# A change to a kernel

A Trainium2 kernel in raw Bass. Each change is traced through the code before it is run; then its result is given, and at the end why.

## The inputs

From the reference program:

~~~python
D_MODEL = 1024
BATCH = 1
SEQ = 512
DEPTH = 2
A_WIDTH = 512
A_GROUPS = 8
A_CHUNK = 128
B_HEADS = 8
B_NOPE = 64
B_ROPE = 32
B_VDIM = 64
B_QK = B_NOPE + B_ROPE
B_Q_LORA = 384
B_KV_LORA = 256
Q_BLOCK = 128
ROPE_BASE = 10000.0
C_HEADS = 8
C_DK = 64
C_DV = 64
C_CONV = 4
C_CHUNK = 64
C_QKV = C_HEADS * (2 * C_DK + C_DV)
C_Z = C_HEADS * C_DV
N_BRANCH = 3
BRANCH_WIDTH = 512
D_FF = 4 * D_MODEL
EPS = 1e-6
SPLIT_SIZES = (A_WIDTH, A_WIDTH, B_Q_LORA, B_KV_LORA, B_ROPE, C_QKV, C_Z, C_HEADS, C_HEADS, N_BRANCH * D_MODEL)
D_IN = 2 * A_WIDTH + B_Q_LORA + B_KV_LORA + B_ROPE + C_QKV + C_Z + 2 * C_HEADS + N_BRANCH * D_MODEL
kernel_name = "hybrid_gated_gmlp_mla_deltanet"
_drawn_inputs = setup_inputs
def setup_inputs(seed: int = 0) -> dict:
    key = jax.random.key(seed)
    ks = jax.random.split(key, 24)
    f32 = jnp.float32
    def nrm(k, shape, scale):
        return jax.random.normal(k, shape, f32) * scale
    def gain(k, shape):
        return 1.0 + 0.02 * jax.random.normal(k, shape, f32)
    x = jax.random.normal(ks[0], (BATCH, SEQ, D_MODEL), f32)
    offset = jax.random.randint(ks[1], (BATCH, 1), 0, 4096, dtype=jnp.int32)
    positions = offset + jnp.arange(SEQ, dtype=jnp.int32)[None, :]
    dt = jnp.exp(jax.random.uniform(ks[15], (DEPTH, C_HEADS), f32) * (jnp.log(0.1) - jnp.log(0.001)) + jnp.log(0.001))
    return {
        "x": x,
        "positions": positions,
        "norm1_g": gain(ks[2], (DEPTH, D_MODEL)),
        "w_in": nrm(ks[3], (DEPTH, D_MODEL, D_IN), D_MODEL ** -0.5),
        "sgu_norm_g": gain(ks[4], (DEPTH, A_WIDTH)),
        "w_spatial": nrm(ks[5], (DEPTH, A_GROUPS, A_CHUNK, A_CHUNK), A_CHUNK ** -0.5),
        "b_spatial": gain(ks[6], (DEPTH, A_GROUPS, A_CHUNK)),
        "q_lat_norm_g": gain(ks[7], (DEPTH, B_Q_LORA)),
        "w_q_up": nrm(ks[8], (DEPTH, B_Q_LORA, B_HEADS * B_QK), B_Q_LORA ** -0.5),
        "kv_lat_norm_g": gain(ks[9], (DEPTH, B_KV_LORA)),
        "w_kv_up": nrm(ks[10], (DEPTH, B_KV_LORA, B_HEADS * (B_NOPE + B_VDIM)), B_KV_LORA ** -0.5),
        "q_norm_g": gain(ks[11], (DEPTH, B_QK)),
        "k_norm_g": gain(ks[12], (DEPTH, B_QK)),
        "conv_w": nrm(ks[13], (DEPTH, C_CONV, C_QKV), C_CONV ** -0.5),
        "a_log": jnp.log(jax.random.uniform(ks[14], (DEPTH, C_HEADS), f32, 1.0, 16.0)),
        "dt_bias": dt + jnp.log(-jnp.expm1(-dt)),
        "o_norm_g": gain(ks[16], (DEPTH, C_DV)),
        "w_branch": nrm(ks[17], (DEPTH, N_BRANCH, BRANCH_WIDTH, D_MODEL), BRANCH_WIDTH ** -0.5),
        "w_out": nrm(ks[18], (DEPTH, D_MODEL, D_MODEL), D_MODEL ** -0.5),
        "norm2_g": gain(ks[19], (DEPTH, D_MODEL)),
        "w_ff1": nrm(ks[20], (DEPTH, D_MODEL, D_FF), D_MODEL ** -0.5),
        "w_ff2": nrm(ks[21], (DEPTH, D_FF, D_MODEL), D_FF ** -0.5),
    }
def setup_inputs(seed=0):
    import zlib
    import numpy as np
    out = dict(_drawn_inputs(seed))
    spreads = {}
    factors = {'norm1_g': 2.69,
     'sgu_norm_g': 8.0,
     'b_spatial': 6.48,
     'q_lat_norm_g': 8.0,
     'kv_lat_norm_g': 8.0,
     'q_norm_g': 8.0,
     'k_norm_g': 8.0,
     'o_norm_g': 6.561}
    for name, (base, spread) in spreads.items():
        noise = np.random.default_rng([zlib.crc32(name.encode()), seed]).standard_normal(out[name].shape)
        drawn = base * np.exp(spread * noise) if base else spread * noise
        out[name] = __import__('jax').numpy.asarray(drawn.astype(out[name].dtype))
    for name, factor in factors.items():
        out[name] = (out[name] * factor).astype(out[name].dtype)
    return out
~~~

## The kernel

This version passes the check below. Parts that the changes do not touch are left out, as marked.

~~~python
from contextlib import ExitStack
import numpy as np
import concourse.bass as bass
from concourse import mybir
F32 = mybir.dt.float32
F32R = mybir.dt.float32r
I32 = mybir.dt.int32
BF16 = mybir.dt.bfloat16
ALU = mybir.AluOpType
ACT = mybir.ActivationFunctionType
AX = mybir.AxisListType
P = 128
DEPTH = 2
SEQ = 512
D = 1024
TT = SEQ // P
KD = D // P
A_WIDTH, A_GROUPS = 512, 8
HEADS = 8
PAIRS = HEADS // 2
NOPE, ROPE, VDIM = 64, 32, 64
QK = NOPE + ROPE
Q_LORA, KV_LORA = 384, 256
CHUNK, CDIM = 64, 64
# ... lines 25 to 28 left out
ROPE_BASE = 10000.0
# ... lines 30 to 37 left out
C_B = C_Z + 512
# ... lines 39 to 45 stand in the diff
    + [("lat", j) for j in range(5)] + [("z", j) for j in range(4)] + [("av", j) for j in range(3)]
# ... lines 47 to 69 left out
RAW, RING = 2, 4
FF0 = UNIT_NO[("ff1", 0)]
assert U % RING == 0 and FF0 % RING == 0
CST = {}
# ... lines 74 to 76 left out
    CST[_name] = (_at, _at + _n)
    _at += _n
NCST = _at
NCST_F32 = CST["pair"][0]
LOW, STACK = 32, 32 + HEADS
PRM = {}
# ... lines 83 to 85 left out
    PRM[_name] = (_at, _at + _n)
    _at += _n
NPRM = _at
ROUND = 1.5 * 2.0 ** 23
TWO_PI = (6.28125, 8117 * 2.0 ** -22, 2 * np.pi - 6.28125 - 8117 * 2.0 ** -22)
ROPE_STEPS = 16
class Steps:
    def __init__(self):
        self.n = 0
    def next(self):
        self.n += 1
        return self.n
# ... lines 98 to 121 left out
def hybrid_trunk(nc, stream, params, x, positions, constants, out):
    with ExitStack() as ctx:
        def sb(name, shape, dt=F32):
            return ctx.enter_context(nc.sbuf_tensor(name, shape, dt))
        def sem(name):
            return ctx.enter_context(nc.semaphore(name))
        hHi, hLo = sb("hHi", [P, KD, SEQ], F32R), sb("hLo", [P, KD, SEQ], F32R)
        wraw = sb("wraw", [P, RAW, UCOLS])
        wHi, wLo = sb("wHi", [P, RING, UCOLS], F32R), sb("wLo", [P, RING, UCOLS], F32R)
        cst, prm = sb("cst", [P, NCST_F32]), sb("prm", [P, NPRM])
        identr, inclr = sb("identr", [P, P], F32R), sb("inclr", [P, CHUNK], F32R)
        identb, causalb = sb("identb", [P, P], BF16), sb("causalb", [P, P], BF16)
        headr, pairr = sb("headr", [P, HEADS, P], F32R), sb("pairr", [P, 2, PAIRS, P], F32R)
        posi, posf = sb("posi", [P, TT], I32), sb("posf", [P, TT])
        trig = sb("trig", [P, 2, TT, ROPE // 2])
        epsb, epsb64, lnscale = sb("epsb", [P, 1]), sb("epsb64", [P, 1]), sb("lnscale", [P, 1])
# ... lines 138 to 143 stand in the diff
        rowmax, negmax = sb("rowmax", [P, 2]), sb("negmax", [P, 2])
        psums, pinv = sb("psums", [P, 2, HEADS]), sb("pinv", [P, 2, HEADS])
# ... lines 146 to 151 left out
        selin = at(32, "selin", [STACK, (PAIRS + HEADS) * P])
# ... lines 153 to 156 left out
        sg, gy = at(96, "sg", tile2), at(100, "gy", tile2)
# ... lines 158 to 160 left out
        gtok, gone = at(68, "gtok", [P, TT, STACK]), at(69, "gone", [P, 2, TT, HEADS])
        lnkq, abc, late = at(70, "lnkq", [P, 2, TT, HEADS]), at(71, "abc", [P, 3, TT, HEADS]), at(75, "late", [P, TT, HEADS])
        absplit = at(72, "absplit", [P, 3, TT, STACK], F32R)
        xrow, arow, krT = at(88, "xrow", [P, SEQ]), at(90, "arow", [P, SEQ]), at(92, "krT", [ROPE, SEQ])
        bsplit, rowsr = at(64, "bsplit", [STACK, SEQ], F32R), at(66, "rowsr", [P, TT, 2, CHUNK], F32R)
# ... lines 166 to 184 left out
        biasr = at(88, "biasr", [STACK, P], F32R)
# ... lines 186 to 190 left out
        def c(name, i=0, n=None, parts=P):
            a, b = CST[name]
            return cst[0:parts, a + i * (n or 0):(a + (i + 1) * n if n else b)]
        def p(name, i=None, parts=P):
            a, b = PRM[name]
# ... lines 196 to 202 stand in the diff
        unit_high = sem("unit_high")
        split_begun = sem("split_begun")
        unit_split, unit_done = sem("unit_split"), sem("unit_done")
        x_stored, prm_loaded, x_loaded = sem("x_stored"), sem("prm_loaded"), sem("x_loaded")
        h_lo, x_copied, sq_ready = sem("h_lo"), sem("x_copied"), sem("sq_ready")
        acc_step, stat_summed, rl_done, rstd_ready = sem("acc_step"), sem("stat_summed"), sem("rl_done"), sem("rstd_ready")
# ... lines 209 to 249 left out
        vector_step, scalar_step = sem("vector_step"), sem("scalar_step")
        bank_read = [sem(f"bank_read{bank}") for bank in range(2)]
        per = PerLayer
# ... lines 253 to 260 left out
        def _(sp):
            def load_unit(n, slot):
                sp.dma_start(wraw[:, slot], stream[bass.ds(n, 1)].rearrange("a p n -> p (a n)")
                             ).then_inc(raw_loaded[slot], 16)
# ... lines 265 to 272 stand in the diff
                    sp.wait_ge(unit_split, n + slot - RAW + 1)
                    load_unit(n + slot, slot)
        @block.gpsimd
        def _(pool):
            def split(slot, loads, done_before):
                raw = slot % RAW
                pool.wait_ge(raw_loaded[raw], 16 * loads)
                pool.sem_inc(split_begun, 1)
                nc.gpsimd.tensor_scalar(wHi[:, slot], wraw[:, raw], 1.0, 0.0, ALU.mult, ALU.add).then_inc(unit_high, 1)
                pool.wait_ge(unit_high, done_before + 1)
                nc.gpsimd.tensor_tensor(wLo[:, slot], wraw[:, raw], wHi[:, slot].bitcast(F32),
                                        ALU.subtract).then_inc(unit_split, 1)
            for slot in range(RING):
                split(slot, slot // RAW + 1, slot)
            with pool.Fori(1, DEPTH * U // RING) as turn:
                n = turn * RING
                for slot in range(RING):
                    pool.wait_ge(unit_done, n + slot - RING + 1)
# ... lines 291 to 297 stand in the diff
                    return ps[:, 2 + n]
# ... lines 299 to 303 left out
                def turn_x():
                    for d in range(KD):
# ... lines 306 to 312 left out
                            last = nc.tensor.transpose(sums_bank(d)[:, t * P:(t + 1) * P], xin[:, t, d * P:(d + 1) * P], ident)
# ... lines 314 to 319 stand in the diff
                    slot = unit % RING
                    pe.wait_ge(unit_split, layer * per.unit_split + done)
                    for dd in range(4):
# ... lines 323 to 331 left out
                        for i in range(2):
                            k, w = 2 * kk + i, i * 512 + dd * P
                            last = passes(sums_bank(d), (wHi, wLo), np.s_[:, slot, w:w + P], (fHi[b], fLo[b]), np.s_[:, k], k == 0, k == 7)
# ... lines 335 to 344 left out
                def project(tile, steps=range(KD)):
                    n, u = TILE_NO[tile], UNIT_NO[tile]
                    if steps[0] == 0:
                        if n >= 2:
                            pe.wait_ge(bank_read[n % 2], layer * per.bank_read + n // 2)
                        pe.wait_ge(unit_split, layer * per.unit_split + u + 1)
                    slot = u % RING
                    for k in steps:
                        if n == 0:
                            pe.wait_ge(h_lo, layer * per.h_lo + k + 1)
                        last = passes(bank_of(n), (wHi, wLo), np.s_[:, slot, k * P:(k + 1) * P], (hHi, hLo), np.s_[:, k], k == 0, k == KD - 1)
                    if steps[-1] == KD - 1:
                        last.then_inc(unit_done, 1)
# ... lines 358 to 370 left out
                def cumulate():
                    pe.wait_ge(g_token, layer * per.g_token + 1)
                    pe.wait_ge(tri_done, 1)
# ... lines 374 to 412 left out
                def prep(tt):
# ... lines 414 to 420 left out
                    pair = 2 + 2 * (tt % 2)
# ... lines 422 to 443 left out
                def lower_products():
                    pe.wait_ge(inv_placed, layer * per.inv_placed + 1)
                    pe.wait_ge(linv_ready, layer * per.linv_ready + 2)
                    pe.wait_ge(kr_copied, layer * per.kr_copied + 1)
                    for hf in range(2):
                        for ch in range(2):
                            for n in range(16):
                                g = 16 * hf + n
                                tt, h = divmod(g, HEADS)
                                last = mm(S(2 + 2 * hf + ch)[64 * ch + 32:64 * ch + 64, 32 * n:32 * n + 32],
                                          gated[64 * ch:64 * ch + 32, tt, 0, h, 32:64], upper[64 * ch:64 * ch + 32, g], start=True, stop=True)
                            last.then_inc(lower_done, 1)
                def corner_products():
                    pe.wait_ge(inv_placed, layer * per.inv_placed + 3)
                    for hf in range(2):
                        for ch in range(2):
                            pe.wait_ge(lower_copied, layer * per.lower_copied + 2 * hf + ch + 1)
                            for n in range(16):
                                g = 16 * hf + n
                                tt, h = divmod(g, HEADS)
                                last = mm(S(2 * hf + ch)[64 * ch:64 * ch + 32, 32 * n:32 * n + 32],
                                          lower[64 * ch + 32:64 * ch + 64, g], gated[64 * ch + 32:64 * ch + 64, tt, 0, h, 32:64], start=True, stop=True)
                            last.then_inc(corner_done, 1)
# ... lines 467 to 502 left out
                def branch_out(br, first, beside=None):
                    for d2 in range(4):
# ... lines 505 to 511 left out
                        slot = u % RING
# ... lines 513 to 531 left out
                for i in range(12):
                    if i or layer:
                        project((("k", "q", "v")[i // 4], i % 4))
# ... lines 535 to 542 left out
                    if i == 9:
                        turn_rows()
                        pe.wait_ge(consts_done, 1)
# ... lines 546 to 548 left out
                for j in range(5):
# ... lines 550 to 569 stand in the diff
                        turn_delta_output(m // 2 - 2)
                project(("av", 2))
# ... lines 572 to 574 left out
                for n in range(2):
                    u = UNIT_NO[("kvup", n)]
                    slot = u % RING
                    pe.wait_ge(unit_split, layer * per.unit_split + u + 1)
                    for t in range(TT):
# ... lines 580 to 582 left out
                        for k in range(2):
                            last = passes(S(g % 4), (latHi, latLo), np.s_[:, 3 + k, t * P:(t + 1) * P],
# ... lines 585 to 590 left out
                for n in range(2):
                    u = UNIT_NO[("qup", 2 * n)]
                    slot = u % RING
# ... lines 594 to 633 left out
                def weigh_pair(pair):
                    i, j = pair // 4, pair % 4
                    pe.wait_ge(pT_copied, layer * per.pT_copied + 2 * pair + 2)
# ... lines 637 to 708 left out
                for q in range(4):
                    b = q % 2
                    for f in range(8):
                        n, slot = 8 * q + f, f % RING
# ... lines 713 to 724 left out
                    norm = 2 * layer + 2 if q == 3 and layer < DEPTH - 1 else None
                    for half in range(2):
                        for kk in range(4):
# ... lines 728 to 732 left out
                            if half and q == 3 and layer == DEPTH - 1:
                                turn_out(kk)
                if layer == DEPTH - 1:
                    for d in range(4, KD):
# ... lines 737 to 746 stand in the diff
                    act.wait_ge(h_lo, 8 * norm + d + 1)
                    nc.scalar.activation(sums_bank(d) if d else acc[:], sums_bank(d), ACT.Square).then_inc(sq_ready, 1)
                if norm % 2 == 0:
                    act.wait_ge(prm_loaded, 16 * (norm // 2 + 1))
# ... lines 751 to 757 left out
            def stream_root(norm):
                act.wait_ge(stat_summed, norm + 1)
                nc.scalar.activation(rl[:], ps[:, 4], ACT.Ln, bias=epsb[:], scale=1.0 / D).then_inc(rl_done, 1)
                act.wait_ge(rl_done, norm + 1)
                nc.scalar.activation(rstdT[:], rl[:], ACT.Exp, scale=-0.5).then_inc(rstd_ready, 1)
            def store_stream(norm):
                act.wait_ge(x_copied, 8 * norm + 8)
                act.dma_start(out.rearrange("(p a) d -> p (a d)", p=P), xT[:].rearrange("p k s -> p (k s)")).then_inc(x_stored, 16)
# ... lines 766 to 772 stand in the diff
                nc.scalar.copy(pairr[rows, ch].rearrange("p j n -> p (j n)"), selin[:, 0:PAIRS * P])
                nc.scalar.copy(headr[rows, :, 64 * ch:64 * ch + 64], selin[:, PAIRS * P:].rearrange("p (h n) -> p h n", h=HEADS)[:, :, 0:64])
                nc.scalar.copy(inclr[64 * ch:64 * ch + 64], c("incl")[64 * ch:64 * ch + 64, 64 * ch:64 * ch + 64])
# ... lines 776 to 783 stand in the diff
                def S(n):
                    return ps[:, 2 + n]
                def inverse_root(o, i, scale):
                    f(o, i, ACT.Ln, bias=epsb[0:o.shape[0]], scale=scale).then_inc(scalar_step, 1)
                    act.wait_ge(scalar_step, steps.next())
# ... lines 789 to 818 left out
                def chunk_exps(m):
# ... lines 820 to 823 left out
                    act.wait_ge(qk_bcast, layer * per.qk_bcast + m + 1)
# ... lines 825 to 836 stand in the diff
                        f(lnkq[:, 1], sums[:, 1], ACT.Ln, bias=epsb64[:], scale=float(CDIM)).then_inc(ln_done, 1)
                        act.wait_ge(cum_done, layer * per.cum_done + 1)
# ... lines 839 to 844 stand in the diff
                act.wait_ge(c_turned, layer * per.c_turned + 1)
                for ch in range(2):
                    ins = nc.scalar.copy(rowsr[64 * ch:64 * ch + STACK, :, 1],
                                         S(4)[0:STACK].rearrange("p (t c s) -> p t c s", t=TT, c=2)[:, :, ch])
                ins.then_inc(c_rows, 1)
                act.wait_ge(b_turned, layer * per.b_turned + 1)
                nc.scalar.copy(bsplit[:], S(5)[0:STACK]).then_inc(bsplit_ready, 1)
# ... lines 852 to 864 left out
                def take_z(j):
                    n = TILE_NO[("z", j)]
                    act.wait_ge(z_scaled, layer * per.z_scaled + j + 1)
                    f(szz[:, j], bank_of(n), ACT.Silu).then_inc(bank_read[n % 2], 1)
                    if j == 3:
                        act.wait_ge(bank_read[n % 2], layer * per.bank_read + n // 2 + 1)
                        act.sem_inc(z_ready, 4)
# ... lines 872 to 877 stand in the diff
                    square_lat(j)
# ... lines 879 to 882 left out
                f(linv[:, 1], S(3), ACT.Ln, bias=epsb[:], scale=1.0 / KV_LORA).then_inc(lln_done, 1)
# ... lines 884 to 890 stand in the diff
                        act.wait_ge(lower_done, layer * per.lower_done + 2 * hf + ch + 1)
# ... lines 892 to 904 stand in the diff
                        act.wait_ge(osum_ready, layer * per.osum_ready + tt - 1)
# ... lines 906 to 911 left out
                for m in range(CHUNKS):
                    tt, ch = divmod(m, 2)
                    hs = np.s_[64 * ch:64 * ch + 64]
# ... lines 915 to 923 left out
                early, final = np.s_[:, :, 0:3 * P], np.s_[:, :, 3 * P:]
# ... lines 925 to 933 left out
                def heads_scale(n, order):
                    act.wait_ge(qkss_ready, layer * per.qkss_ready + order + 1)
# ... lines 936 to 941 stand in the diff
                        if t == TT - 1:
# ... lines 943 to 964 left out
                            f(avT[:, j], avT[:, j], ACT.Gelu).then_inc(av_ready, 1)
# ... lines 966 to 971 stand in the diff
                        f(khT[0:QK, 2 * m:2 * m + 2], ps[0:QK, 2 + 2 * (m % 2):4 + 2 * (m % 2)], ACT.Copy, scale=p("kgt", 0, QK)).then_inc(qk_copied_a, 1)
# ... lines 973 to 1023 left out
                for j in range(4):
# ... lines 1025 to 1030 stand in the diff
                    act.wait_ge(h_lo, (layer + 1) * per.h_lo)
                    act.dma_start(prm[:], params[layer + 1]).then_inc(prm_loaded, 16)
# ... lines 1033 to 1038 left out
                if layer < DEPTH - 1:
# ... lines 1040 to 1042 left out
                else:
                    for d in range(KD):
                        act.wait_ge(out_turned, d + 1)
                        nc.scalar.copy(ost[:, :, d * P:(d + 1) * P], bank_of(d).rearrange("p (t n) -> p t n", t=TT)).then_inc(ost_copied, 1)
                        if d in (3, 5, 7):
                            act.wait_ge(ost_copied, d + 1)
                            cols = np.s_[(0 if d == 3 else (d - 1) * P):(d + 1) * P]
                            act.dma_start(out[:, cols].rearrange("(t p) d -> p t d", p=P), ost[:, :, cols]).then_inc(out_stored, 16)
            act.wait_ge(x_stored, 16 * DEPTH)
            act.wait_ge(prm_loaded, 16 * DEPTH)
# ... lines 1053 to 1067 stand in the diff
                else:
                    dve.wait_ge(unit_done, done + d // 4 * 4 + 4)
            def stream_low(norm, full, done):
# ... lines 1071 to 1074 left out
                def accumulate(d):
# ... lines 1076 to 1078 left out
                    nc.vector.tensor_tensor(acc[:], acc[:], sums_bank(d), ALU.add).then_inc(acc_step, 1)
                if norm % 2 == 0:
                    dve.wait_ge(prm_loaded, 16 * (norm // 2 + 1))
                for d in range(KD):
                    if norm:
                        sums_ready(d, full, done)
                        nc.vector.tensor_tensor(sums_bank(d), sums_bank(d), xT[:, d], ALU.add).then_inc(x_added, 1)
# ... lines 1086 to 1088 left out
                        accumulate(d - 2)
# ... lines 1090 to 1119 stand in the diff
                    return ps[:, 2 + n]
                def scaled(o, tile):
                    dve.wait_ge(unit_done, layer * per.unit_done + UNIT_NO[tile] + 1)
                    return tt_(o, bank_of(TILE_NO[tile]), rstdT[:], ALU.mult)
                def take(o, tile):
                    scaled(o, tile).then_inc(bank_read[TILE_NO[tile] % 2], 1)
                def branch_merge(br, first, after=None, finished=None):
                    gate = sg if first else sg2
                    for d in range(KD):
# ... lines 1129 to 1135 left out
                        dst = merged[:, d] if first == 0 else gy[:, d % 2]
# ... lines 1137 to 1140 left out
                        if first:
                            dve.wait_ge(y_read, layer * per.y_read + 8 * first + d + 1)
                            ins = tt_(merged[:, d], merged[:, d], gy[:, d % 2], ALU.add)
# ... lines 1144 to 1149 left out
                            finished(d)
# ... lines 1151 to 1173 stand in the diff
                    src, dst = bank_of(TILE_NO[(name, j)]), convd[:, i % 2]
                    scaled(src, (name, j)).then_inc(vector_step, 1)
                    dve.wait_ge(vector_step, steps.next())
                    if i >= 2:
                        dve.wait_ge(act_tile, layer * per.act_tile + i - 1)
                    ts_(dst, src, p("conv", w0 + 3), None, ALU.mult).then_inc(vector_step, 1)
                    dve.wait_ge(vector_step, steps.next())
                    for back in range(1, CONV):
                        ins = stt(dst[:, back:], src[:, 0:SEQ - back], p("conv", w0 + 3 - back), dst[:, back:], ALU.mult, ALU.add)
                        if back < CONV - 1:
                            ins.then_inc(vector_step, 1)
                            dve.wait_ge(vector_step, steps.next())
# ... lines 1186 to 1199 left out
                for i in range(9):
                    conv(i)
                    if i == 0:
                        stt(arow[0:STACK], xrow[0:STACK], -1.0, xrow[0:STACK], ALU.mult, ALU.max).then_inc(soft_abs, 1)
                    if i == 2:
                        dve.wait_ge(soft_ln, layer * per.soft_ln + 1)
                        ts_(slope[0:HEADS], expa[:], -1.0, None, ALU.mult)
# ... lines 1207 to 1212 stand in the diff
                        nc.vector.tensor_copy(gtok[:], turned)
                        for ch in range(2):
                            rows = np.s_[64 * ch:64 * ch + 64]
                            ins = nc.vector.tensor_copy(gone[rows, ch], turned[rows, :, 0:HEADS])
# ... lines 1217 to 1219 left out
                stt(abc[:, 2], lnkq[:, 0], -0.5, gsum, ALU.mult, ALU.subtract)
                stt(abc[:, 1], lnkq[:, 1], -0.5, gsum, ALU.mult, ALU.add)
                stt(abc[:, 0], lnkq[:, 0], -0.5, gsum, ALU.mult, ALU.add).then_inc(vector_step, 1)
                dve.wait_ge(vector_step, steps.next())
                tt_(late[:], abc[:, 2], glast, ALU.add).then_inc(weights_done, 1)
                tt_(abc[:, 0], abc[:, 0], gtok[:, :, LOW:STACK], ALU.add).then_inc(vector_step, 1)
                dve.wait_ge(vector_step, steps.next())
                nc.vector.tensor_copy(absplit[:, :, :, 0:HEADS], abc[:]).then_inc(vector_step, 1)
                dve.wait_ge(vector_step, steps.next())
                tt_(absplit[:, :, :, LOW:STACK], abc[:], absplit[:, :, :, 0:HEADS].bitcast(F32), ALU.subtract).then_inc(rows_split, 1)
# ... lines 1230 to 1256 left out
                for g in range(4):
                    rows = np.s_[32 * g:32 * g + 32]
# ... lines 1259 to 1269 left out
                for k in range(31):
                    part = outer[:, 0:(k + 1) * (31 - k)].rearrange("p (j i) -> p j i", j=k + 1)
                    tt_(part, xt[:, 0:k + 1, k:k + 1].broadcast_to([P, k + 1, 31 - k]),
                        lanes[:, k:k + 1, k + 1:].broadcast_to([P, k + 1, 31 - k]), ALU.mult).then_inc(inv_step, 1)
                    dve.wait_ge(inv_step, layer * per.inv_step + 2 * k + 1)
                    tt_(xt[:, 0:k + 1, k + 1:], xt[:, 0:k + 1, k + 1:], part, ALU.subtract).then_inc(inv_step, 1)
# ... lines 1276 to 1287 left out
                for g in (0, 2):
                    rows = np.s_[32 * g:32 * g + 32]
# ... lines 1290 to 1292 left out
                for g in (1, 3, 0, 2):
                    rows = np.s_[32 * g:32 * g + 32]
# ... lines 1295 to 1303 left out
                def scale_o(tt):
                    dve.wait_ge(oinv_ready, layer * per.oinv_ready + tt + 1)
                    tt_(by_head(o_tm[:, tt]), by_head(o_tm[:, tt]), ostat[:, tt].unsqueeze(2).broadcast_to([P, HEADS, 64]), ALU.mult).then_inc(on_done, 1)
                def gate_o(tt):
                    dve.wait_ge(o_token_turned, layer * per.o_token_turned + tt + 1)
                    ts = np.s_[:, :, tt * P:(tt + 1) * P]
                    stt(oval[ts], S(4 + tt % 2).rearrange("p (j n) -> p j n", j=PAIRS), p("onorm", 0), szz[ts], ALU.mult, ALU.mult).then_inc(oval_ready, 1)
                def split_o(part, done):
                    dve.wait_ge(b_hi, layer * per.b_hi + done)
                    tt_(bLo[part], oval[part], bHi[part].bitcast(F32), ALU.subtract).then_inc(b_lo, 1)
                dve.wait_ge(z_ready, layer * per.z_ready + 4)
                dve.wait_ge(state_zero, layer * per.state_zero + 1)
                for m in range(CHUNKS):
# ... lines 1317 to 1322 left out
                    tt_(sdec[:], state[:], eglb[:, :, m:m + 1].broadcast_to([P, PAIRS, P]), ALU.mult).then_inc(sdec_done, 1)
# ... lines 1324 to 1329 left out
                    tt_(state[64:128, :, 64:128], sdec[64:128, :, 64:128], upd[64:128, :, 64:128], ALU.add).then_inc(state_done, 1)
# ... lines 1331 to 1344 left out
                def latent(d):
                    if d < 5:
# ... lines 1347 to 1350 left out
                        stt(ltmp[:, d % 2], latT[:, d], g, linv[:, 0 if d < 3 else 1], ALU.mult, ALU.mult).then_inc(lat_val, 1)
# ... lines 1352 to 1359 left out
                nc.vector.tensor_copy(ktm[:, :, :, NOPE:], krope[:].unsqueeze(2).broadcast_to([P, TT, HEADS, ROPE])).then_inc(kr_placed, 1)
# ... lines 1361 to 1364 left out
                def rotate_heads(n):
# ... lines 1366 to 1380 left out
                    tt_(x2, rtmp[:, 1], other, ALU.add).then_inc(qk_ready, 1)
                ropes = S(5).rearrange("p (n i t r) -> p n i t r", n=2, i=4, t=TT)
                dve.wait_ge(trig_done, 1)
# ... lines 1384 to 1391 left out
                tt_(heads(ktm), heads(ktm), headstat[:, 1].unsqueeze(2).broadcast_to([P, TT * HEADS, QK]), ALU.mult).then_inc(qk_scaled, 1)
# ... lines 1393 to 1444 left out
                invert_sums(3)
# ... lines 1446 to 1451 stand in the diff
                dve.wait_ge(vector_step, steps.next())
                nc.vector.tensor_copy(biasr[0:HEADS], p("bsp", parts=HEADS)).then_inc(vector_step, 1)
                dve.wait_ge(vector_step, steps.next())
                tt_(biasr[LOW:LOW + HEADS], p("bsp", parts=HEADS), biasr[0:HEADS].bitcast(F32), ALU.subtract)
                dve.wait_ge(ainv_ready, layer * per.ainv_ready + 1)
                for j in range(4):
                    stt(avT[:, j], avT[:, j], p("sgu", j), ainv[:], ALU.mult, ALU.mult).then_inc(av_scaled, 1)
# ... lines 1459 to 1476 left out
                for q in range(4):
                    for n in range(8):
# ... lines 1479 to 1485 left out
                        stt(relu[:, n % 2], bank_of(n), 0.0, rstdT[:], ALU.max, ALU.mult).then_inc(relu_done, 1)
                        dve.wait_ge(relu_done, layer * per.relu_done + seen + 1)
                        tt_(bank_of(n), relu[:, n % 2], relu[:, n % 2], ALU.mult).then_inc(fsq_step, 1)
# ... lines 1489 to 1494 stand in the diff
                    else:
                        for d in range(KD):
                            sums_ready(d, full, done)
                            tt_(xT[:, d], xT[:, d], sums_bank(d), ALU.add).then_inc(x_added, 1)
def shape_constants():
    t = np.zeros((P, NCST), np.float32)
    def put(name, a):
        a = np.asarray(a, np.float32)
        t[:a.shape[0], CST[name][0]:CST[name][0] + a.reshape(a.shape[0], -1).shape[1]] = a.reshape(a.shape[0], -1)
# ... lines 1504 to 1506 left out
    put("incl", np.where(same & (i <= m), 0.0, NEG))
# ... lines 1508 to 1522 left out
    freq = (np.float32(1) / (np.float32(ROPE_BASE) ** (np.arange(half, dtype=np.float32) / np.float32(half)))).astype(np.float32)
# ... lines 1524 to 1601 left out
~~~

## The check

Each version is built for the chip and then run in the instruction-level simulator with its race detector on. The run must end, and the outputs must be finite and agree with the reference within bounds. A version can fail by a data race, a semaphore race, a deadlock, NaN or inf, wrong values, a read of memory that it has not written, or a refusal by the build. The simulator fills memory that was never written with NaN and refuses most reads of bytes that still belong to an earlier tile.

## Change 1, to the kernel above

~~~diff
--- before.py
+++ after.py
@@ -39,7 +39,7 @@
 C_A = C_B + HEADS
 GATES = C_A + HEADS
 D_IN = GATES + 3 * D
-MISC_ROPE, MISC_B, MISC_A = 0, 32, 64
+MISC_A, MISC_B, MISC_ROPE = 0, 32, 64
 TILES = (
     [("misc", 0)]
     + [("k", j) for j in range(4)] + [("q", j) for j in range(4)] + [("v", j) for j in range(4)]
@@ -138,6 +138,7 @@
         rstdT = sb("rstdT", [P, SEQ])
         token = sb("token", [P, 2, TT, HEADS])
         eglb, expa = sb("eglb", [P, PAIRS, CHUNKS]), sb("expa", [HEADS, 1])
+        sgn = sb("sgn", [STACK, 1])
         slope, tri = sb("slope", [STACK, 1]), sb("tri", [P, P])
         ostat = sb("ostat", [P, TT, HEADS])
         headstat = sb("headstat", [P, 2, TT * HEADS])
@@ -196,7 +197,7 @@
             return prm[0:parts, a:b] if i is None else prm[0:parts, a + i:a + i + 1]
         ident = c("ident")
         const_zero, tri_done = sem("const_zero"), sem("tri_done")
-        consts_in, sel_in, pos_in, consts_done = sem("consts_in"), sem("sel_in"), sem("pos_in"), sem("consts_done")
+        ident_in, tables_in, consts_done = sem("ident_in"), sem("tables_in"), sem("consts_done")
         x_in, x_turned = [sem(f"x{part}_in") for part in range(4)], sem("x_turned")
         rope_step, trig_done = sem("rope_step"), sem("trig_done")
         raw_loaded = [sem(f"raw{slot}_loaded") for slot in range(RAW)]
@@ -265,8 +266,12 @@
             for part in range(4):
                 cols = np.s_[part * 256:(part + 1) * 256]
                 sp.dma_start(xin[:, :, cols], x[:, cols].rearrange("(t p) d -> p t d", p=P)).then_inc(x_in[part], 16)
-            for slot in range(RAW):
-                load_unit(slot, slot)
+                if part % 2:
+                    load_unit(part // 2, part // 2)
+            sp.dma_start(cst[:, P:], constants[:, P:NCST_F32]).then_inc(tables_in, 16)
+            sp.dma_start(posi[:], positions).then_inc(tables_in, 16)
+            sp.dma_start(selin[:], constants[0:STACK, CST["pair"][0]:CST["sel"][1]]).then_inc(tables_in, 16)
+            sp.dma_start(prm[:, PRM["bsp"][0]:], params[0][:, PRM["bsp"][0]:]).then_inc(tables_in, 16)
             with sp.Fori(1, DEPTH * U // RAW) as turn:
                 n = turn * RAW
                 for slot in range(RAW):
@@ -291,7 +296,7 @@
                     split(slot, turn * (RING // RAW) + (slot // RAW + 1), n + slot)
         @block.tensor
         def _(pe):
-            pe.wait_ge(consts_in, 16)
+            pe.wait_ge(ident_in, 16)
             for layer in range(DEPTH):
                 mm = nc.tensor.matmul
                 def S(n):
@@ -314,6 +319,7 @@
                         last.then_inc(x_turned, 1)
                 def sum_stream(norm):
                     pe.wait_ge(acc_step, 7 * norm + 7)
+                    pe.wait_ge(tables_in, 64)
                     mm(S(2), c("ones"), acc[:], start=True, stop=True).then_inc(stat_summed, 1)
                 def wide_sums(d2s, b, unit, done, norm):
                     half, kk = d2s
@@ -550,20 +556,20 @@
                     project(("lat", j))
                     if j < 4:
                         prep(j)
+                project(("z", 0))
                 pe.wait_ge(tok_scaled, layer * per.tok_scaled + 8)
                 for t in range(TT):
                     last = nc.tensor.transpose(S(4)[:, t * ROPE:(t + 1) * ROPE], krT[:, t * P:(t + 1) * P], c("ident", parts=ROPE)[:, 0:ROPE])
                 last.then_inc(kr_turned, 1)
-                project(("z", 0))
                 for j in range(5):
                     pe.wait_ge(lsq_ready, layer * per.lsq_ready + j + 1)
                     last = mm(S(2 if j < 3 else 3), c("ones"), lsq[:, j % 2], start=j in (0, 3), stop=j in (2, 4))
                     last.then_inc(lsq_step, 1)
                 project(("z", 1))
+                lower_products()
                 project(("z", 2))
-                lower_products()
+                corner_products()
                 project(("z", 3))
-                corner_products()
                 for m in range(CHUNKS):
                     recur(m)
                     if m in (4, 6):
@@ -737,10 +743,11 @@
                         turn_out(d)
         @block.scalar
         def _(act):
-            act.dma_start(cst[:], constants[:, 0:NCST_F32]).then_inc(consts_in, 16)
-            act.dma_start(prm[:], params[0]).then_inc(prm_loaded, 16)
-            act.dma_start(posi[:], positions).then_inc(pos_in, 16)
-            act.dma_start(selin[:], constants[0:STACK, CST["pair"][0]:CST["sel"][1]]).then_inc(sel_in, 16)
+            def roots_and_exponents():
+                nc.scalar.preload_act_table_set("natural_log_exp_and_others")
+            act.dma_start(cst[:, 0:P], constants[:, 0:P]).then_inc(ident_in, 16)
+            act.dma_start(prm[:, 0:PRM["bsp"][0]], params[0][:, 0:PRM["bsp"][0]]).then_inc(prm_loaded, 16)
+            roots_and_exponents()
             def stream_high(norm, ready, count):
                 gain = "g2" if norm % 2 else "g1"
                 def square(d):
@@ -766,7 +773,7 @@
             stream_high(0, x_turned, 0)
             store_stream(0)
             stream_root(0)
-            act.wait_ge(sel_in, 16)
+            act.wait_ge(tables_in, 64)
             act.wait_ge(const_zero, 1)
             for ch in range(2):
                 rows = np.s_[64 * ch:64 * ch + STACK]
@@ -776,8 +783,6 @@
             nc.scalar.copy(identr[:], ident)
             nc.scalar.copy(identb[:], ident)
             nc.scalar.copy(causalb[:], c("causal")).then_inc(consts_done, 1)
-            act.wait_ge(rope_step, ROPE_STEPS)
-            nc.scalar.activation(trig[:], trig[:], ACT.Sin).then_inc(trig_done, 1)
             steps = Steps()
             for layer in range(DEPTH):
                 f = nc.scalar.activation
@@ -825,12 +830,14 @@
                     f(S(2 + m % 2), S(2 + m % 2), ACT.Exp).then_inc(qk_exp, 1)
                 for i in range(9):
                     if i == 1:
+                        roots_and_exponents()
                         act.wait_ge(soft_abs, layer * per.soft_abs + 1)
                         f(arow[0:STACK], arow[0:STACK], ACT.Exp, scale=-1.0).then_inc(scalar_step, 1)
                         act.wait_ge(scalar_step, steps.next())
                         f(expa[:], p("alog", parts=HEADS), ACT.Exp)
                         f(arow[0:STACK], arow[0:STACK], ACT.Ln, bias=1.0).then_inc(soft_ln, 1)
                     if i == 8:
+                        roots_and_exponents()
                         act.wait_ge(csq_summed, layer * per.csq_summed + 8)
                         sums = S(0)[:, 0:2 * TT * HEADS].rearrange("p (a t h) -> p a t h", a=2, t=TT)
                         f(lnkq[:, 0], sums[:, 0], ACT.Ln, bias=epsb[:])
@@ -839,6 +846,9 @@
                         f(eglb[:].rearrange("p j (t c) -> p c t j", c=2), S(1)[:, 256:288].rearrange("p (c t j) -> p c t j", c=2, t=TT),
                           ACT.Exp).then_inc(egl_done, 1)
                     take_conv(i)
+                    if i == 7 and layer == 0:
+                        act.wait_ge(rope_step, ROPE_STEPS)
+                        nc.scalar.activation(trig[:], trig[:], ACT.Sin).then_inc(trig_done, 1)
                 act.wait_ge(weights_done, layer * per.weights_done + 1)
                 f(token[:, 0], late[:], ACT.Exp)
                 f(token[:, 1], gtok[:, :, LOW:STACK], ACT.Exp).then_inc(token_done, 1)
@@ -872,6 +882,7 @@
                 act.wait_ge(act_tile, layer * per.act_tile + 12)
                 square_lat(0)
                 square_lat(1)
+                roots_and_exponents()
                 act.wait_ge(kr_turned, layer * per.kr_turned + 1)
                 nc.scalar.copy(krope[:], S(4)[:, 0:TT * ROPE].rearrange("p (t r) -> p t r", t=TT)).then_inc(kr_copied, 1)
                 for j in range(2, 5):
@@ -884,7 +895,7 @@
                 for n in range(2):
                     act.wait_ge(lln_done, layer * per.lln_done + n + 1)
                     f(linv[:, n], linv[:, n], ACT.Exp, scale=-0.5).then_inc(linv_ready, 1)
-                for j in range(3):
+                for j in range(2):
                     take_z(j)
                 for hf in range(2):
                     for ch in range(2):
@@ -892,13 +903,15 @@
                         rows = np.s_[64 * ch + 32:64 * ch + 64]
                         f(lower[rows, 16 * hf:16 * hf + 16].rearrange("p n s -> p (n s)"), S(2 + 2 * hf + ch)[rows], ACT.Copy, scale=-1.0
                           ).then_inc(lower_copied, 1)
-                take_z(3)
+                take_z(2)
                 for hf in range(2):
                     for ch in range(2):
                         rows = np.s_[64 * ch:64 * ch + 32]
                         act.wait_ge(corner_done, layer * per.corner_done + 2 * hf + ch + 1)
                         nc.scalar.copy(gated[rows, 2 * hf:2 * hf + 2, 0, :, 32:64],
                                        S(2 * hf + ch)[rows].rearrange("p (t h s) -> p t h s", t=2, h=HEADS)).then_inc(corner_placed, 1)
+                take_z(3)
+                roots_and_exponents()
                 def square_o(tt):
                     act.wait_ge(o_copied, layer * per.o_copied + 2 * tt + 2)
                     if tt >= 2:
@@ -936,6 +949,7 @@
                     f(headstat[:, n], headstat[:, n], ACT.Ln, bias=epsb[:], scale=1.0 / QK).then_inc(scalar_step, 1)
                     act.wait_ge(scalar_step, steps.next())
                     f(headstat[:, n], headstat[:, n], ACT.Exp, scale=-0.5, bias=lnscale[:] if n == 0 else 0.0).then_inc(qkr_ready, 1)
+                roots_and_exponents()
                 act.wait_ge(y_read, layer * per.y_read + 8)
                 for n in range(2):
                     for t in range(TT):
@@ -966,6 +980,7 @@
                 act.wait_ge(up_copied, layer * per.up_copied + 16)
                 act.wait_ge(qkss_ready, layer * per.qkss_ready + 1)
                 f(qksq[:], qtm[:], ACT.Square).then_inc(qksq_ready, 1)
+                roots_and_exponents()
                 for m in range(5):
                     act.wait_ge(qk_turned, layer * per.qk_turned + m + 1)
                     if m < 4:
@@ -1025,6 +1040,7 @@
                     act.wait_ge(bval_ready, layer * per.bval_ready + j + 1)
                     nc.scalar.copy(bHi[:, j], aval[:, j]).then_inc(b_hi, 1)
                 branch_gates(0, 2)
+                roots_and_exponents()
                 stream_high(2 * layer + 1, x_added, layer * per.x_added)
                 stream_root(2 * layer + 1)
                 if layer < DEPTH - 1:
@@ -1053,15 +1069,15 @@
             act.wait_ge(out_stored, 48)
         @block.vector
         def _(dve):
-            turns = Steps()
+            turns, steps = Steps(), Steps()
             nc.vector.memset(headr[:].bitcast(F32), 0.0)
             nc.vector.memset(pairr[:].bitcast(F32), 0.0).then_inc(const_zero, 1)
             nc.vector.memset(slope[:], -1.0)
+            nc.vector.memset(sgn[:], -1.0)
+            nc.vector.memset(sgn[0:LOW], 1.0)
             nc.vector.memset(epsb[:], EPS)
             nc.vector.memset(epsb64[:], CDIM * EPS)
             nc.vector.memset(lnscale[:], float(np.log(QK ** -0.5)))
-            dve.wait_ge(consts_in, 16)
-            nc.vector.tensor_scalar(tri[:], c("incl"), -1.0, None, ALU.is_ge).then_inc(tri_done, 1)
             def sums_ready(d, full, done):
                 if d % 4 < 3:
                     dve.wait_ge(sums_full, full + d // 4 * 3 + d % 4 + 1)
@@ -1090,30 +1106,38 @@
                 low(KD - 1)
                 accumulate(KD - 2)
                 accumulate(KD - 1)
+            def zero_rows():
+                nc.vector.memset(rowsr[:].bitcast(F32), 0.0)
+                nc.vector.memset(absplit[:].bitcast(F32), 0.0)
+                nc.vector.memset(gone[:], 0.0).then_inc(vector_step, 1)
+                dve.wait_ge(vector_step, steps.next())
+            def rotation_angles():
+                dve.wait_ge(tables_in, 64)
+                nc.vector.tensor_copy(posf[:], posi[:]).then_inc(rope_step, 1)
+                dve.wait_ge(rope_step, turns.next())
+                ang = [gy[:, n, 0:TT * 16].rearrange("p (t r) -> p t r", t=TT) for n in range(2)]
+                cyc = gy[:, 0, TT * 16:2 * TT * 16].rearrange("p (t r) -> p t r", t=TT)
+                for n in range(2):
+                    nc.vector.tensor_tensor(ang[n], posf[:].unsqueeze(2).broadcast_to([P, TT, 16]),
+                                                       c("freq").unsqueeze(1).broadcast_to([P, TT, 16]), ALU.mult).then_inc(rope_step, 1)
+                    dve.wait_ge(rope_step, turns.next())
+                    nc.vector.tensor_scalar(cyc, ang[n], float(1 / (2 * np.pi)), 0.25 * n, ALU.mult, ALU.add).then_inc(rope_step, 1)
+                    dve.wait_ge(rope_step, turns.next())
+                    nc.vector.tensor_scalar(cyc, cyc, ROUND, -ROUND, ALU.add, ALU.add).then_inc(rope_step, 1)
+                    dve.wait_ge(rope_step, turns.next())
+                    for part in TWO_PI:
+                        nc.vector.scalar_tensor_tensor(ang[n], cyc, -part, ang[n], ALU.mult, ALU.add).then_inc(rope_step, 1)
+                        dve.wait_ge(rope_step, turns.next())
+                    if n:
+                        nc.vector.tensor_scalar(ang[n], ang[n], float(np.pi / 2), None, ALU.add).then_inc(rope_step, 1)
+                        dve.wait_ge(rope_step, turns.next())
+                    nc.vector.tensor_scalar(trig[:, n], ang[n], 3.1415925, -3.1415925, ALU.min, ALU.max).then_inc(rope_step, 1)
+                    dve.wait_ge(rope_step, turns.next())
+                assert turns.n == ROPE_STEPS, turns.n
+            zero_rows()
             stream_low(0, 0, 0)
-            dve.wait_ge(pos_in, 16)
-            nc.vector.tensor_copy(posf[:], posi[:]).then_inc(rope_step, 1)
-            dve.wait_ge(rope_step, turns.next())
-            ang = [gy[:, n, 0:TT * 16].rearrange("p (t r) -> p t r", t=TT) for n in range(2)]
-            cyc = gy[:, 0, TT * 16:2 * TT * 16].rearrange("p (t r) -> p t r", t=TT)
-            for n in range(2):
-                nc.vector.tensor_tensor(ang[n], posf[:].unsqueeze(2).broadcast_to([P, TT, 16]),
-                                                   c("freq").unsqueeze(1).broadcast_to([P, TT, 16]), ALU.mult).then_inc(rope_step, 1)
-                dve.wait_ge(rope_step, turns.next())
-                nc.vector.tensor_scalar(cyc, ang[n], float(1 / (2 * np.pi)), 0.25 * n, ALU.mult, ALU.add).then_inc(rope_step, 1)
-                dve.wait_ge(rope_step, turns.next())
-                nc.vector.tensor_scalar(cyc, cyc, ROUND, -ROUND, ALU.add, ALU.add).then_inc(rope_step, 1)
-                dve.wait_ge(rope_step, turns.next())
-                for part in TWO_PI:
-                    nc.vector.scalar_tensor_tensor(ang[n], cyc, -part, ang[n], ALU.mult, ALU.add).then_inc(rope_step, 1)
-                    dve.wait_ge(rope_step, turns.next())
-                if n:
-                    nc.vector.tensor_scalar(ang[n], ang[n], float(np.pi / 2), None, ALU.add).then_inc(rope_step, 1)
-                    dve.wait_ge(rope_step, turns.next())
-                nc.vector.tensor_scalar(trig[:, n], ang[n], 3.1415925, -3.1415925, ALU.min, ALU.max).then_inc(rope_step, 1)
-                dve.wait_ge(rope_step, turns.next())
-            assert turns.n == ROPE_STEPS, turns.n
-            steps = Steps()
+            dve.wait_ge(tables_in, 64)
+            nc.vector.tensor_scalar(tri[:], c("incl"), -1.0, None, ALU.is_ge).then_inc(tri_done, 1)
             for layer in range(DEPTH):
                 tt_, ts_, stt = nc.vector.tensor_tensor, nc.vector.tensor_scalar, nc.vector.scalar_tensor_tensor
                 def S(n):
@@ -1151,23 +1175,15 @@
                     if first == 2:
                         dve.wait_ge(m_hi, layer * per.m_hi + 8)
                         tt_(fLo[0][:, 7], merged[:, 7], fHi[0][:, 7].bitcast(F32), ALU.subtract).then_inc(m_lo, 1)
-                dve.wait_ge(stat_summed, layer * per.stat_summed + 1)
-                nc.vector.memset(rowsr[:].bitcast(F32), 0.0)
-                nc.vector.memset(absplit[:].bitcast(F32), 0.0)
-                nc.vector.memset(gone[:], 0.0)
-                nc.vector.memset(xrow[0:40], 0.0).then_inc(vector_step, 1)
-                dve.wait_ge(vector_step, steps.next())
                 dve.wait_ge(unit_done, layer * per.unit_done + UNIT_NO[("misc", 0)] + 1)
                 b0 = bank_of(0)
                 dve.wait_ge(rstd_ready, layer * per.rstd_ready + 1)
-                rows = np.s_[MISC_A:MISC_A + HEADS]
-                tt_(b0[rows], b0[rows], rstdT[rows], ALU.mult).then_inc(vector_step, 1)
-                rows = np.s_[MISC_B:MISC_B + HEADS]
-                stt(xrow[32:32 + HEADS], b0[rows], -1.0, rstdT[rows], ALU.mult, ALU.mult)
-                dve.wait_ge(vector_step, steps.next())
-                ts_(xrow[0:HEADS], b0[MISC_A:MISC_A + HEADS], p("dt", parts=HEADS), None, ALU.add)
+                stt(xrow[0:STACK], b0[0:STACK], sgn[:], rstdT[0:STACK], ALU.mult, ALU.mult).then_inc(vector_step, 1)
                 rows = np.s_[MISC_ROPE:MISC_ROPE + ROPE]
                 tt_(krT[:], b0[rows], rstdT[rows], ALU.mult).then_inc(bank_read[TILE_NO[("misc", 0)] % 2], 1)
+                dve.wait_ge(vector_step, steps.next())
+                ts_(xrow[0:HEADS], xrow[0:HEADS], p("dt", parts=HEADS), None, ALU.add).then_inc(vector_step, 1)
+                dve.wait_ge(vector_step, steps.next())
                 def conv(i):
                     name, j = ("k", "q", "v")[i // 4], i % 4
                     w0 = ({"q": 0, "k": 4, "v": 8}[name] + j) * CONV
@@ -1207,6 +1223,8 @@
                         stt(xrow[0:STACK], xrow[0:STACK], 0.0, arow[0:STACK], ALU.max, ALU.add).then_inc(soft_done, 1)
                         dve.wait_ge(soft_done, layer * per.soft_done + 1)
                         ts_(xrow[0:STACK], xrow[0:STACK], slope[:], None, ALU.mult).then_inc(decay_rows, 1)
+                    if i == 6 and layer == 0:
+                        rotation_angles()
                     if i == 4:
                         dve.wait_ge(g_turned, layer * per.g_turned + 1)
                         turned = S(1)[:, 0:TT * STACK].rearrange("p (t r) -> p t r", t=TT)
@@ -1446,6 +1464,7 @@
                 take(auT[:, 3], ("au", 3))
                 normalise(3)
                 outputs_low(3)
+                dve.wait_ge(tables_in, 64)
                 tt_(p("wsp").rearrange("p (g n) -> p g n", g=8), p("wsp").rearrange("p (g n) -> p g n", g=8),
                                        c("tril").unsqueeze(1).broadcast_to([P, 8, P]), ALU.mult).then_inc(wsp_masked, 1)
                 nc.vector.memset(biasr[:].bitcast(F32), 0.0).then_inc(vector_step, 1)
@@ -1489,6 +1508,8 @@
                         dve.wait_ge(fsq_step, layer * per.fsq_step + seen + 1)
                         dve.wait_ge(f_hi, layer * per.f_hi + seen + 1)
                         tt_(fLo[q % 2][:, n], bank_of(n), fHi[q % 2][:, n].bitcast(F32), ALU.subtract).then_inc(f_lo, 1)
+                    if q == 3 and layer < DEPTH - 1:
+                        zero_rows()
                     full, done = layer * per.sums_full + 6 * q + 6, layer * per.unit_done + q * 16 + FF0 + 8
                     if q == 3 and layer < DEPTH - 1:
                         stream_low(2 * layer + 2, full, done)
~~~

### Trace

1. The diff in order:
   - `MISC_A` and `MISC_ROPE` swap partitions (0 and 64).
   - `sgn` [40,1] is new. `ident_in` and `tables_in` replace `consts_in`, `sel_in` and `pos_in`.
   - SP interleaves units 0 and 1 with the x parts, then issues four DMAs on `tables_in`.
   - PE waits `ident_in`, then `tables_in` in `sum_stream`. `project(("z", 0))` moves before the `krT` transposes. `lower_products` moves before z2, and `corner_products` before z3.
   - ACT splits the cst and prm loads, moves Sin into the conv loop, adds `roots_and_exponents`, and takes z2 and z3 one place later.
   - DVE hoists `steps`, adds `zero_rows` and `rotation_angles`, moves `tri`, and forms `xrow` in one `stt`.

2. Does any wait on `tables_in` accept a partial sum? Four DMAs add 16 each, 64 in all, and every wait asks for 64. No subset reaches that, so the sharing is harmless. `ident_in` and `prm_loaded` have one DMA each for their first 16.

3. Who reads cst columns above P before those bytes land?
   - PE's first printed use is `c("ones")`, behind `pe.wait_ge(tables_in, 64)`; later PE reads follow in program order.
   - ACT reads `c("incl")` and `c("causal")` after its own wait at 64.
   - DVE reads `c("incl")` for `tri` after `dve.wait_ge(tables_in, 64)`.
   - `c("freq")` and `c("tril")` sit behind waits too.
   - The early split needs ident in the first P columns. The order of CST is left out, but `NCST_F32 = CST["pair"][0]` bounds the second load.

4. prm: the first DMA covers columns below `PRM["bsp"][0]`, and SP's covers the rest. DVE reads `p("wsp")` and `p("bsp")` after a wait for 64. The reload `act.dma_start(prm[:], params[layer + 1])` is issued by ACT, which has waited 64 before the layer loop, so it cannot cross SP's load. Layer 1's readers wait `prm_loaded` at 32. The total is 32, as the final wait expects.

5. SP queue: x part 0, x part 1, unit 0, x part 2, x part 3, unit 1, then the tables. `raw_loaded[0]` and `raw_loaded[1]` each rise once by 16. The loop then starts at turn 1 with n = 2, as before. None of the table DMAs waits, so SP cannot stall there.

6. `sgn`: DVE writes -1 to rows 0..39, then +1 to rows 0..31. Both writes are on DVE with no wait between. ScalarE and VectorE queues are strict FIFO per the Trainium skill's PSUM page. Its VectorE page warns that DRAIN does not make a same-engine read-after-write safe, but this pair is write after write. The reader comes after `zero_rows`, whose `vector_step` wait follows both memsets. Values: rows 0..31 are 1, rows 32..39 are -1. Whether the detector objects to the overlapping writes is not shown.

7. `xrow`: the stt takes `b0[0:40]` (PSUM), `rstdT[0:40]` (SBUF) and a [40,1] scalar. That is one PSUM tensor input, and all start at partition 0. It writes all 40 rows, replacing the removed memset. Rows 0..7 are +a·rstd, and rows 32..39 are -b·rstd, the former signs. Rows 8..31 take whatever misc columns 8..31 hold; the host packing is left out. `misc` is projected as a full 128-column tile, so the bytes are written.
   `krT` reads `b0[64:96]` and `rstdT[64:96]` into partitions 0..31; the passing code already moved 64..71 to 0..7. `ts_` for dt waits on `vector_step`, and a second wait follows it. `bank_read` still rises once, after both reads of b0.

8. Counts of `vector_step`: the memset pair moved into `zero_rows` (one inc, one next). The new xrow code has two incs and two nexts. `steps` is created once at the top of DVE and never reset. Between layers 0 and 1, `zero_rows` runs in program order. `rope_step` still makes 16 steps: 1, then n=0 gives 7, then n=1 gives 8.

9. The removed `stat_summed` wait guarded memsets of rowsr (66), gone (69) and absplit (72). In layer 0 `zero_rows` now runs while xin is arriving. Do these overlap xin or acc? Their addresses are among the left-out lines. For layer 1 it runs after the eighth `f_lo` of layer 0's q = 3; `relu` reads are complete, since DVE waited `fsq_step` and `f_hi` for each. PE may still read fHi and fLo, whose places are not printed either. No printed address contradicts the move.

10. `rotation_angles` writes gy at 100, now after conv(6), with `sg` at 96, `xrow` at 88 and `krT` at 92 apart from it. The place of `convd` is left out. Each dependent angle step is waited. ACT waits 16 after `take_conv(7)`; DVE supplies it after conv(6), needing nothing from ACT in between. Sin then precedes `trig_done`, which DVE awaits before rotating. No cycle there.

11. z order. Counting TILES: misc 0, k/q/v 1..12, lat 13..17, z 18..21. PE's z2 (tile 20) needs bank 0 read after z0, and z3 (21) needs z1 read. ACT takes z0 and z1 before the lower copies, so both are available. `lower_products` waits `linv_ready` 2 and `kr_copied` 1, both issued by ACT before z0. The lower copies feed `corner_products`; ACT's z2 comes between, and PE projects z2 before the corner. ACT's z3 follows the four corner copies, and PE's z3 follows `corner_products`. PE and ACT agree.

12. DVE is the third party. z2 now follows `inv_placed` 1, and z3 follows `inv_placed` 3. If DVE scaled z2 before its first `inv_placed`, PE and DVE would block each other. The lines holding both are left out, and the diff leaves them alone. The old order already required z3's scaling after `inv_placed` 1. Nothing printed forms the cycle.

13. Kr: z0 needs tile 16 read, before kr transposes. ACT's `kr_turned` wait comes after `square_lat(1)`, which PE's z0 does not need. S(4) is copied to krope, and `kr_copied` is awaited by `lower_products` before its banks S(2)..S(5) are overwritten.

14. `preload_act_table_set` writes no tensor. The Trainium skill's ScalarE page lists `natural_log_exp_and_others` as holding both exp and ln. The inserted calls carry no semaphore.

15. Weighing: no printed line yields a race, a cycle or wrong counts. The riskiest access is `zero_rows` before `stream_low`, whose reader side is closed by `dve.wait_ge(vector_step, steps.next())`, while the overlap with xin stays unseen. Next are DVE's z2 scaling against `inv_placed`, and gy as scratch during the convs. The forecast is a pass, with a hang or race as the residual risk.

Verdict before the run: it passes the check (chance of passing: 62 in 100).

### Result

The version failed with a data race.

~~~text
RaceCondition: Single-core race (core 0)
WRITE(sgn) without proper synchronization with prior op WRITE(sgn) which is DVE instruction #4, but this WRITE is only synchronized with DVE instructions through #0.
Prior Instruction I-11565 : DVE Memset out=[dt.float32@sgn_set:[[1, 40], [1, 1]]] mode=Const constant=3212836864 
Current Instruction I-11566 : DVE Memset out=[dt.float32@sgn_set:[[1, 32], [1, 1]]] mode=Const constant=1065353216 
~~~

## Trying a fix

The race is between two writes on DVE. The prior write, instruction #4, is `nc.vector.memset(sgn[:], -1.0)`: constant 3212836864 is -1.0 and its shape is 40 rows. The current write is `nc.vector.memset(sgn[0:LOW], 1.0)`: constant 1065353216 is 1.0 over 32 rows. Both cover rows 0 to 31. Nothing between them waits, so the current write is synchronized only through #0, before #4. Step 6 saw the overlap but rested on queue order, which does not count as completion here. The added pair of memsets set it off. A repair must order the writes or make them disjoint. Rows 32 to 39 alone need -1, so narrowing the first write gives the same values without a semaphore. The other printed initial memsets share no rows of one tensor.

~~~diff
--- before.py
+++ after.py
@@ -1074,5 +1074,5 @@
             nc.vector.memset(pairr[:].bitcast(F32), 0.0).then_inc(const_zero, 1)
             nc.vector.memset(slope[:], -1.0)
-            nc.vector.memset(sgn[:], -1.0)
+            nc.vector.memset(sgn[LOW:STACK], -1.0)
             nc.vector.memset(sgn[0:LOW], 1.0)
             nc.vector.memset(epsb[:], EPS)
~~~

The writes now cover rows 32 to 39 and 0 to 31, so they share no byte and all 40 rows are still written before the `stt` that reads `sgn`. The wait on `vector_step` in `zero_rows` follows both. No count or space changes. The first fault stopped the run early, so the left-out addresses under `zero_rows` and `gy`, and the z2 order, remain untested. A pass is somewhat likelier than not. Chance of passing: 64 in 100.

The patched version passed the check.

The pass confirms that disjoint memsets of `sgn` cure the fault: all 40 rows still get their values, and no wait is added. Nothing of the change is given up, and the printed code shows no other place to mend. The run also found no fault in `zero_rows`, in the use of `gy` as scratch or in the moved z tiles, though it tested none of these alone; the patched version was not run on a chip.

## Why change 1 failed

The message shows the rule for DVE at work: two overlapping writes need a wait or an explicit drain between them, even though both stand in the same queue. The kernel before the change had no `sgn`; the sign of the b rows was the immediate -1.0 in the `stt` that wrote `xrow[32:32 + HEADS]`.

For the chip, the Trainium skill's PSUM page calls VectorE's queue strict FIFO. Its VectorE page says the next op does not start until the pipe empties, except that one which is not held starts earlier. It also says that this DRAIN is no data-visibility fence. Neither version was run on a chip, so whether the 1.0 could lose to the -1.0 there stays open.

The trace in hindsight. Step 6 had the exact pair, then closed on the reader's wait and left open "Whether the detector objects to the overlapping writes". Step 15 dropped the matter and ranked other accesses as riskiest. Strict FIFO had been allowed to stand in for completion order.

The printed code showed the answer. The passing kernel orders a same-engine rewrite by semaphore: the memset of `biasr` increments `vector_step` and is waited for before `nc.vector.tensor_copy(biasr[0:HEADS], ...)` overwrites part of it. The `sgn` pair has neither increment nor wait.

Step 15's claim that "no printed line yields a race" is false. The accesses that it ranked as riskiest brought no failure in the run of the patched version.

To carry over. When a raw kernel writes a tile and then rewrites any of the same bytes on VectorE, check for a semaphore wait that covers the first write, or an explicit drain, between the two writes, or make them write disjoint bytes; a wait before the reader does not order the writes.
